# A change to a kernel

A Trainium2 kernel in raw Bass. Each change is traced through the code before it is run; then its result is given, and at the end why.

## The inputs

From the reference program:

~~~python
D_MODEL = 1024
BATCH = 1
SEQ = 128
DEPTH = 2
DEC_BATCH = 1
DEC_SEQ = 512
PAST_LEN = 128
GRID_W = 64
N_MIXERS = 2
N_ATTN_LAYERS = (DEPTH + N_MIXERS - 1) // N_MIXERS
N_SSD_LAYERS = DEPTH // N_MIXERS
N_HEADS = 16
N_KV_HEADS = 4
HEAD_DIM = D_MODEL // N_HEADS
KV_REP = N_HEADS // N_KV_HEADS
ROPE_THETA = 10000.0
Q_BLOCK = 128
SSD_EXPAND = 2
D_INNER = SSD_EXPAND * D_MODEL
SSD_HEAD_DIM = 64
SSD_HEADS = D_INNER // SSD_HEAD_DIM
SSD_GROUPS = 4
SSD_REP = SSD_HEADS // SSD_GROUPS
D_STATE = 128
D_CONV = 5
CHUNK = 128
CONV_DIM = D_INNER + 2 * SSD_GROUPS * D_STATE
IN_PROJ_DIM = D_INNER + CONV_DIM + 2 * SSD_HEADS
N_EXPERTS = 16
N_EXPERT_GROUPS = 4
EXPERTS_PER_GROUP = N_EXPERTS // N_EXPERT_GROUPS
TOP_K = 2
D_FF_EXPERT = D_MODEL // 4
EPS = 1e-6
kernel_name = "hybrid_gqa_ssd_moe_diffusion_step"
F32 = jnp.float32
~~~

The reference program's inputs, by name, type and shape:

~~~text
x_prompt: float32 [1, 128, 1024]
x_sample: float32 [1, 512, 1024]
c: float32 [1, 1024]
c_ctx: float32 [1024]
cache_k: float32 [1, 1, 128, 4, 64]
cache_v: float32 [1, 1, 128, 4, 64]
state_ssm: float32 [1, 1, 2, 32, 64, 128]
mod_w: float32 [2, 1024, 6144]
mod_b: float32 [2, 6144]
norm1_g: float32 [2, 1024]
norm2_g: float32 [2, 1024]
attn_w_qkv: float32 [1, 1024, 1536]
attn_q_norm_g: float32 [1, 64]
attn_k_norm_g: float32 [1, 64]
attn_w_o: float32 [1, 1024, 1024]
ssd_in_proj: float32 [1, 1024, 5184]
ssd_conv_w: float32 [1, 5, 3072]
ssd_conv_b: float32 [1, 3072]
ssd_dt_bias: float32 [1, 2, 32]
ssd_a_log: float32 [1, 2, 32]
ssd_d: float32 [1, 32]
ssd_norm_g: float32 [1, 2048]
ssd_out_proj: float32 [1, 2048, 1024]
router_w: float32 [1024, 16]
router_b: float32 [16]
expert_w_gate: float32 [2, 16, 1024, 256]
expert_w_up: float32 [2, 16, 1024, 256]
expert_w_down: float32 [2, 16, 256, 1024]
~~~

## The kernel

This version passes the check below. Parts that the changes do not touch are left out, as marked.

~~~python
import math
import numpy as np
import concourse.bass as bass
from concourse import mybir
from contextlib import ExitStack
F32 = mybir.dt.float32
I32 = mybir.dt.int32
U32 = mybir.dt.uint32
ALU = mybir.AluOpType
ACT = mybir.ActivationFunctionType
AX = mybir.AxisListType
P = 128
D = 1024
KD = D // P
SEQ, DEC = 128, 512
TOK = SEQ + DEC
NT = TOK // P
PAST = 128
GRID_W = 64
NH, NKV, HD = 16, 4, 64
QK = (NH + NKV) * HD
DI = 2048
SH, SG, SP, SN = 32, 4, 64, 128
HG = SH // SG
NE, NG, EG = 16, 4, 4
FF = D // 4
EPS = 1e-6
BASE, EXTRA = 96, 64
PACKS = NE * BASE // P
OVERS = 9
MAXX = 20
ROWS = NE * BASE + MAXX * EXTRA + 2 * P
PG = 1024
T_ID, T_UP, T_LOW, T_GT, T_LT, T_ONE = (i * P for i in range(6))
T_COS = 6 * P
T_SIN = T_COS + (NT - 1) * HD
T_IOTA = T_SIN + (NT - 1) * HD
T_TIE = T_IOTA + MAXX
T_SUM = T_TIE + NE
T_END = T_SUM + NE
# ... lines 41 to 43 left out
    for at, m in ((T_ID, r == c), (T_UP, r <= c), (T_LOW, r >= c), (T_GT, r > c), (T_LT, r < c), (T_ONE, r >= 0)):
# ... lines 45 to 47 left out
    pos = np.arange(DEC)
# ... lines 49 to 61 left out
        self.eng, self.sem, self.n = eng, sem, 0
# ... lines 63 to 66 left out
def backbone(nc, x_prompt, x_sample, c, c_ctx, cache_k, cache_v, state_ssm, mod_w, mod_b, norm1_g, norm2_g,
# ... lines 68 to 72 left out
    with ctx:
        def sb(name, shape, dt=F32):
            return ctx.enter_context(nc.sbuf_tensor(name, shape, dt))
        def sem(name):
            return ctx.enter_context(nc.semaphore(name))
# ... lines 78 to 80 left out
        tab = sb("tab", [P, T_END])
        ps = ctx.enter_context(nc.psum_tensor("ps", [P, 8, 512], F32))
        psf = ps[:, :, :].rearrange("p b n -> p (b n)")
        def page(at, n, parts=P):
            a = int(at * PG)
            return mem[0:parts, a:a + n]
        ident = tab[:, T_ID:T_ID + P]
        X = page(0, NT * D).rearrange("p (t n) -> p t n", t=NT)
        HT = page(5, KD * TOK).rearrange("p (k n) -> p k n", k=KD)
        WS = [page(10 + 4 * i, 4 * PG).rearrange("p (k n) -> p k n", k=KD) for i in range(3)]
        MB_ROWS = 3 * KD
# ... lines 92 to 104 left out
        WIDE = D + 16
# ... lines 106 to 138 left out
        def parts(s):
# ... lines 140 to 168 left out
        route = page(41, 2048)
# ... lines 170 to 173 left out
        score, biased, chosen, weighted = (cut(80 * i, NT, NE) for i in range(4))
        above, equal = cut(320, NT * NG, EG, EG), cut(640, NT * NG, EG, EG)
        place, spot, mine = (cut(960 + 80 * i, NT, NE) for i in range(3))
        gsum, gtop = cut(1200, NT, NG), cut(1220, NT, NG)
        count, tiles_of, upto, base = (cut(1240 + 16 * i, NE) for i in range(4))
        wsum, tot = cut(1304, NT), cut(1312, NT)
        steps = cut(1320, MAXX)
        pairs = cut(1960, 2, NT)
        full = cut(1360, NE, OVERS)
        ended = cut(1504, MAXX, NE)
# ... lines 184 to 191 stand in the diff
        XG = [page(43 + i * 33 / 32, WIDE) for i in range(2)]
        XGT = [page(45 + 1 / 16 + i, D).rearrange("p (k n) -> p k n", k=KD) for i in range(2)]
        YO = [page(47 + 1 / 16 + i, D) for i in range(2)]
        SG_, AC, AT = ([page(39 + 3 / 32 + 0.75 * i + 0.25 * j, FF) for i in range(2)] for j in range(3))
        GROW = [page(41 + i, D) for i in range(2)]
        RING = 5
        SURPLUS = (1, 2, 3, 4)
        HELD = [len(range(m, NE, RING)) for m in range(RING)]
        GUW = [[page(at, 4 * PG).rearrange("p (a k n) -> p a k n", a=2, k=KD) for at in order] for order in ((18, 22, 10, 14, 28), (22, 10, 18, 14, 28))]
        WD = [page(at, 2 * D).rearrange("p (k n) -> p k n", k=2) for at in (26, 5, 7, 36, 34)]
# ... lines 202 to 204 left out
        LT = page(43, 2 * P).rearrange("p (a n) -> p a n", a=2)
        PICK = page(9, NT * P).rearrange("p (t n) -> p t n", t=NT)
# ... lines 207 to 213 stand in the diff
        ys_d = nc.dram_tensor("slot_results", (ROWS + 1, D), F32, kind="Internal").ap()
        results = ys_d[1:1 + ROWS].rearrange("(a p) n -> a p n", p=P)
# ... lines 216 to 235 left out
        NGROWS = page(31, P, 2 * KD)
# ... lines 237 to 242 left out
        CWR = page(28, 3072, 6)
# ... lines 244 to 249 left out
        own = tab[:, T_COS:T_COS + NT * HG].rearrange("p (t h) -> p t h", t=NT)
# ... lines 251 to 256 left out
        s_part, s_partc = sem("s_part"), sem("s_partc")
# ... lines 258 to 260 left out
        s_mc, s_mt, s_mrow = sem("s_mc"), sem("s_mt"), sem("s_mrow")
        s_ms, s_mturn, s_mcols = sem("s_ms"), sem("s_mturn"), sem("s_mcols")
        s_apd, s_apa = sem("s_apd"), sem("s_apa")
        s_modst = sems("s_modst", 2)
        s_kv = sem("s_kv")
        s_mb = [sem("s_mb0"), sem("s_mb1"), s_kv, sem("s_mb3")]
        o_dve, o_act = sem("o_dve"), sem("o_act")
        s_sd = sem("s_sd")
# ... lines 269 to 276 stand in the diff
        o_u, o_cv, o_pv, o_y = sem("o_u"), sem("o_cv"), sem("o_pv"), sem("o_y")
        s_zero, s_rows = sem("s_zero"), sem("s_rows")
        s_ssdin, s_pre_pe, s_pre_act, s_pre_dve = (sem(n) for n in "s_ssdin s_pre_pe s_pre_act s_pre_dve".split())
        s_wz, s_less = sem("s_wz"), sem("s_less")
        s_bc, s_own = sem("s_bc"), sem("s_own")
        (s_wx, s_wbc, s_raw, s_ip, s_u, s_c0, s_cv, s_sl, s_tx, s_txe, s_rt, s_rte, s_xsd, s_st, s_ste, s_fs, s_cb,
         s_E, s_M, s_yd, s_yo, s_y, s_D) = (sem(n) for n in (
# ... lines 284 to 286 left out
        s_sub = sem("s_sub")
        s_cst = sem("s_cst")
        s_cq = sems("s_cq", 2)
        s_z, s_zs, s_yz, s_yq, s_ryv, s_ryd, s_yt, s_yte = (
            sem(n) for n in "s_z s_zs s_yz s_yq s_ryv s_ryd s_yt s_yte".split())
        s_op2, s_om, s_xadd, s_out, s_xy = sem("s_op2"), sem("s_om"), sem("s_xadd"), sem("s_out"), sem("s_xy")
        CONV_ORDER = [("x", 0), ("x", 1), ("bc", 0), ("bc", 1), ("x", 2), ("x", 3)]
        TURNS = [(0, 0), (1, 0), (2, 0), (0, 1), (1, 1), (3, 0), (2, 1), (4, 0), (3, 1), (4, 1)]
        UNITS = [(0, 1), (1, 4), (0, 2), (1, 3), (0, 3), (1, 2), (0, 0), (1, 0)]
# ... lines 296 to 302 stand in the diff
            return m
        ES = moe_sems()
        def pack_sems():
            m = {n: sem(f"s_p_{n}") for n in "xt xtc gu silu act at atc dn ycopy".split()}
            for n, count in (("lgu", RING), ("ldn", RING), ("lxg", 2), ("yst", 2)):
                m[n] = sems(f"s_p_{n}", count)
            return m
        PK = pack_sems()
        def turned_at(t, k):
            return (4 + t % 2) * 512 + k * P if k < 2 else (t % 2) * 1024 + (k - 2) * P
        def trips_of(eng, l):
            return eng.value_load(npi[0:1, l:l + 1], min_val=1, max_val=MAXTRIPS)
        def packs_done(eng, l):
            return 0 if l == 0 else eng.snap(trips_of(eng, 0) * 2 + PACKS)
# ... lines 317 to 327 left out
        def _(sp):
# ... lines 329 to 386 left out
            def expert_loads(l):
                pk, d0 = PK, packs_done(sp, l)
# ... lines 389 to 424 left out
                sp.wait_ge(s_partc, 3 * l + 3)
                load_down(3, 3)
                load_down(4, 4)
                for step in range(-2, PACKS):
                    for e in range(RING, NE):
                        if last_pack(e - RING) == step + 1:
                            sp.wait_ge(pk["gu"], d0 + (step + 2))
                            load_in(e, e % RING)
                    for e in range(RING, NE):
# ... lines 434 to 440 stand in the diff
                    later = sp.snap((i + 7) >> 3)
                    free = [sp.snap(i * 2 + d0 + (PACKS - 3 + m) + later * (2, 1, 1)[m]) for m in range(3)]
                    free.append(sp.snap(i * 2 + d0 + PACKS))
# ... lines 444 to 481 left out
            def bc_weights(g):
                sp.wait_ge(s_z, g * 5 + 1)
                for a in range(2):
# ... lines 485 to 491 stand in the diff
            sp.wait_ge(s_cst, 32)
# ... lines 493 to 524 left out
        def _(pe):
            for s in LED["pe"]:
                pe.sem_inc(s, 1)
            def fill(bank, n, c0=2 * P, w=2 * P):
                for _ in range(n):
                    nc.tensor.matmul(ps[:, bank, c0:c0 + w], ident, tab[:, T_COS:T_COS + w] if w > P else ident, start=True, stop=True)
            def norm_transpose(nn, t):
                n = nn * NT + t
                pe.wait_ge(s_h, n + 1)
                if n >= 2:
                    pe.wait_ge(s_hT, n - 1)
                if nn == 2 and t >= 2:
                    pe.wait_ge(s_apd, t + 5)
                for k in range(KD):
                    at = turned_at(t, k) if nn == 2 else (n % 2) * 1024 + k * P
                    last = nc.tensor.transpose(psf[:, at:at + P], H[:, t, k * P:(k + 1) * P], ident)
                last.then_inc(s_ht, 1)
# ... lines 542 to 586 left out
            def mod_chunk(w, n, bank, used):
                b = next(b for b, (n0, n1) in enumerate(BATCHES) if n0 <= n < n1)
                n0, n1 = BATCHES[b]
                at, c0 = 30 - 2 * (n - n0), 0 if bank == 7 else 2 * P
                first, final = (n0, n1 - 1) if b < 2 else (4, 7) if n < 8 else (n, n)
# ... lines 592 to 680 left out
            def scores(s):
# ... lines 682 to 686 left out
                for a in range(2):
                    half = slice(64 * a, 64 * a + 64)
# ... lines 689 to 716 left out
            def values(q, j):
# ... lines 718 to 725 left out
                first, final = (q < 2 or j == 0), j == 4
# ... lines 727 to 792 left out
            for t in range(NT):
# ... lines 794 to 803 left out
                                                start=(k == 0), stop=(k == KD - 1))
                last.then_inc(s_op, 1)
# ... lines 806 to 823 stand in the diff
                                                    start=(t == 0), stop=(t == NT - 1))
# ... lines 825 to 843 stand in the diff
                        if first and k == KD // 2:
                            pe.wait_ge(s_partc, 3 * l + 3)
                        for m, c, w in parts:
                            last = nc.tensor.matmul(ps[c:c + w, 2 + j, :], XGT[j][:, k, c:c + w], GUW[l][m][:, :, k, :],
                                                    start=(k == 0), stop=(k == KD - 1))
                    last.then_inc(pk["gu"], 1)
# ... lines 850 to 868 left out
                def ring(t):
                    parts = [(e % RING, c, w) for e, c, w in pack_parts(t)]
                    loads = [(e % RING, w0[e % RING] + (e // RING + 1)) for e in sorted({e for e, c, w in pack_parts(t)})]
                    return parts, loads
                w0 = [0] * RING if l == 0 else [pe.snap(trips_of(pe, 0) + HELD[m]) if m in SURPLUS else HELD[m] for m in range(RING)]
                dx = 2 * l
                r0 = [0, 0] if l == 0 else [pe.snap(trips_of(pe, 0) + PACKS // 2), pe.snap(trips_of(pe, 0) + (PACKS // 2 + 1))]
                first_rows()
                gate_up(d0, 0, *ring(0), first=True)
# ... lines 878 to 884 stand in the diff
                    if t + 1 < PACKS:
                        gate_up(d0 + (t + 1), (t + 1) % 2, *ring(t + 1))
# ... lines 887 to 893 stand in the diff
                    load = {m: pe.snap(i + w0[m] + (HELD[m] + 1)) for m in SURPLUS}
# ... lines 895 to 912 stand in the diff
                for k in range(KD):
                    last = nc.tensor.matmul(ps[:, 6, t * 64:(t + 1) * 64], HT[:, k, t * P:(t + 1) * P], WDT[:, k, :],
# ... lines 915 to 930 stand in the diff
                if i < 2 and g > 0:
# ... lines 932 to 976 left out
            for g in range(SG):
# ... lines 978 to 992 left out
                turned = 0
# ... lines 994 to 1075 left out
            def out_product(a, t, b):
# ... lines 1077 to 1082 left out
                if t == 0:
                    sem, count = ((s_wbc, 32 * SG + 16), (s_w[0], 16 * 16), (s_w[2], 16 * 12), (s_w[1], 16 * 7))[2 * a + b]
# ... lines 1085 to 1101 left out
            for t in range(NT):
                for b in range(2):
                    out_product(1, t, b)
                if t == 0:
# ... lines 1106 to 1111 stand in the diff
                act.sem_inc(s, 1)
            order = Order(act, o_act)
            def row_lengths(t):
# ... lines 1115 to 1119 left out
                nc.scalar.activation(ssq[:, t:t + 1], ssq[:, t:t + 1], ACT.Sqrt, scale=1.0 / D, bias=eps[:, :]).then_inc(s_sd, 1)
# ... lines 1121 to 1168 left out
            def cache_columns():
                act.wait_ge(s_tq, 16)
                act.wait_ge(s_zero, 4)
                for g in range(NKV):
                    for a in range(2):
                        half = slice(64 * a, 64 * a + 64)
                        last = nc.scalar.activation(KBD[g][half, a * P:(a + 1) * P], ps[half, 7, g * P:(g + 1) * P], ACT.Copy)
                last.then_inc(s_tqe, 1)
            def exponentials(s, a):
# ... lines 1178 to 1181 left out
                bank = 2 * (s % 2) + a
# ... lines 1183 to 1226 left out
            def second_norm(l):
                for t in range(NT + 1):
# ... lines 1229 to 1232 left out
                    if t < NT:
                        act.wait_ge(s_x1, l * NT + t + 1)
                        order(nc.scalar.activation(SQX, X[:, t, :], ACT.Square, accum_out=ssq[:, t:t + 1]))
                        nc.scalar.activation(ssq[:, t:t + 1], ssq[:, t:t + 1], ACT.Sqrt, scale=1.0 / D, bias=eps[:, :]).then_inc(s_sd, 1)
# ... lines 1237 to 1239 left out
            def moe(l):
                second_norm(l)
                act.wait_ge(ES["logit"], (l + 1) * NT)
                nc.scalar.activation(score, ps[:, 2, 0:NT * NE].rearrange("p (t e) -> p t e", t=NT), ACT.Sigmoid)\
# ... lines 1244 to 1253 stand in the diff
                        act.wait_ge(pk["xtc"], turned + (dx + 1))
                        act.dma_start(XG[j], slots[t]).then_inc(pk["lxg"][j], 16)
# ... lines 1256 to 1258 left out
                def act_out(t, j):
                    act.wait_ge(pk["at"], t + 1)
                    nc.scalar.activation(AT[j], ps[:, 4, 2 * j * P:2 * (j + 1) * P], ACT.Copy).then_inc(pk["atc"], 1)
                def result_out(t, j, pack):
                    act.wait_ge(pk["ycopy"], t + 1)
# ... lines 1264 to 1270 stand in the diff
                    last = nc.scalar.activation(XGT[0][:, at:at + KD // 2], psf[:, at * P:(at + KD // 2) * P]
                                                .rearrange("p (k n) -> p k n", k=KD // 2), ACT.Copy).then_inc(s_partc, 1)
                act.wait_ge(s_partc, 3 * l + 3)
                act.sem_inc(pk["xtc"], 1)
                gate(d0, 0)
                rows_out(d0 + 1, 1, 1)
                load_rows(3, 1, d0 + 1)
                for t in range(PACKS):
                    if 0 < t < PACKS - 1:
                        rows_out(d0 + (t + 2), t % 2, (t + 2) % 4)
                        load_rows(t + 4, t % 2, d0 + (t + 2))
                    act_out(d0 + t, t % 2)
                    if t + 1 < PACKS:
                        gate(d0 + (t + 1), (t + 1) % 2)
                    if t in (0, PACKS - 1):
# ... lines 1286 to 1292 stand in the diff
                    for j in range(2):
                        act.wait_ge(pk["xtc"], act.snap(i * 2 + d0 + (PACKS + j + dx + 1)))
                        act.dma_start(XG[j], slots[i * 2 + (PACKS + 2 + j)]).then_inc(pk["lxg"][j], 16)
                    for j in range(2):
                        gate(t[j], j)
# ... lines 1298 to 1304 stand in the diff
                    act.wait_ge(ES["x2"], t + 1)
                    order(nc.scalar.activation(SQY, X[:, t, :], ACT.Square, accum_out=ssq[:, t:t + 1]))
                    nc.scalar.activation(ssq[:, t:t + 1], ssq[:, t:t + 1], ACT.Sqrt, scale=1.0 / D, bias=eps[:, :]).then_inc(s_sd, 1)
                def columns(t):
                    act.wait_ge(s_ht, 2 * NT + t + 1)
                    cc = min(t, 1)
                    for k in range(2, KD):
                        at = turned_at(t, k)
# ... lines 1313 to 1443 left out
        def _(dve):
# ... lines 1445 to 1495 left out
            def factors(l, done, k0, k1):
                first = 2 * l * MB_ROWS
# ... lines 1498 to 1533 left out
            def turned(pair, u):
# ... lines 1535 to 1579 left out
            for t in range(NT):
# ... lines 1581 to 1594 left out
                if t == 0:
                    dve.wait_ge(s_qg, 2)
                if t >= 1:
                    dve.wait_ge(s_tq, 3 * t)
                    dve.wait_ge(s_qn, t + 1)
                    heads = QN.rearrange("p (h d) -> p h d", d=HD)
                    turned_k = T2[:, D:QK].rearrange("p (g d) -> p g d", d=HD)
                    order(nc.vector.tensor_tensor(QF.rearrange("p (h d) -> p h d", d=HD), heads[:, 0:NH],
# ... lines 1603 to 1609 stand in the diff
                else:
                    nc.vector.tensor_copy(QF, QN[:, 0:D])
                    nc.vector.tensor_copy(KOUT, QN[:, D:QK])
                    nc.vector.tensor_copy(KDUP, QN[:, D:QK].rearrange("p (g d) -> p g d", d=HD)
                                          .unsqueeze(2).to_broadcast([P, NKV, 2, HD])).then_inc(s_qf, 1)
# ... lines 1615 to 1627 left out
            def moe(l):
# ... lines 1629 to 1652 left out
                order(V_.tensor_tensor(ge, other, own, ALU.is_equal))
                order(V_.tensor_tensor(ge, ge, tie.to_broadcast([P, NT, NG, NG]), ALU.mult))
                order(V_.tensor_tensor(ga, ga, ge, ALU.add))
                order(V_.tensor_reduce(gtop, ga, AX.X, ALU.add))
# ... lines 1657 to 1663 stand in the diff
                order(V_.tensor_scalar(wsum[:, 0:1], wsum[:, 0:1], -1.0, None, ALU.mult))
                order(V_.tensor_tensor(weighted, weighted, wsum.unsqueeze(2).to_broadcast([P, NT, NE]), ALU.mult))
                order(V_.tensor_scalar(steps, tab[:, T_IOTA:T_IOTA + MAXX], float(EXTRA), float(BASE), ALU.mult, ALU.add))
# ... lines 1667 to 1673 stand in the diff
                                 upto_t[:, 0:NT - 1], ALU.add)
                V_.tensor_copy(place[:, 0], ps[:, 5, 0:NE])
                order(V_.tensor_tensor(full, upto_t[:, NT - 1].unsqueeze(2).to_broadcast([P, NE, OVERS]),
                                       steps[:, 0:OVERS].unsqueeze(1).to_broadcast([P, NE, OVERS]), ALU.is_gt))
                V_.tensor_scalar(mine, place, BASE - 0.5, None, ALU.is_gt)
# ... lines 1679 to 1698 left out
                V_.tensor_tensor(HX[:, :, D + 1], pairs[:, 0], pairs[:, 1], ALU.subtract).then_inc(ES["route"], 1)
                for t in range(NT):
                    V_.tensor_scalar(PICK[:, t], ROWNO, slotf[:, 0, t:t + 1], None, ALU.is_equal).then_inc(o_dve, 1)
                    order.n = order.n + 1
                dve.wait_ge(o_dve, order.n)
                for t in range(NT):
# ... lines 1705 to 1719 stand in the diff
                    dve.wait_ge(pk["silu"], t + 1)
                    V_.tensor_tensor(AC[j], ps[:, 2 + j, FF:2 * FF], SG_[j], ALU.mult).then_inc(pk["act"], 1)
                dx = 2 * l
                s0 = 0 if l == 0 else dve.snap(trips_of(dve, 0) + PACKS // 2)
                def factor_row(j, place, first_row):
# ... lines 1725 to 1731 left out
                def result(t, j, stores):
                    if not early(t):
# ... lines 1734 to 1739 stand in the diff
                dve.wait_ge(pk["xtc"], d0 + (dx + 2))
                factor_row(1, 1, P + 1.0)
                for t in range(PACKS):
# ... lines 1743 to 1753 stand in the diff
                    t = [dve.snap(i * 2 + d0 + (PACKS + j)) for j in range(2)]
                    def factors_done(k):
                        dve.wait_ge(ES["fac"], dve.snap(i * 6 + f0 + k))
                    for j in range(2):
                        dve.wait_ge(pk["xtc"], dve.snap(i * 2 + d0 + (PACKS + j + dx + 1)))
# ... lines 1759 to 1782 left out
                    for j in range(2):
                        activations(t[j], j)
# ... lines 1785 to 1795 stand in the diff
                    V_.tensor_scalar(H[:, t, :], X[:, t, :], ssq[:, t:t + 1], None, ALU.mult).then_inc(s_h, 1)
                def columns(t):
                    dve.wait_ge(s_ht, 2 * NT + t + 1)
                    cc = min(t, 1)
                    for k in range(2):
                        at = turned_at(t, k)
# ... lines 1802 to 1808 stand in the diff
                        scaled(t - 1)
                    if l == 0 and t >= 2:
# ... lines 1811 to 1816 stand in the diff
            bias = DTB.rearrange("p (d h) -> p d h", d=2).unsqueeze(1).to_broadcast([P, NT, 2, SH])
            order(V_.tensor_tensor(sp0, ps[:, 6, 0:320].rearrange("p (t d h) -> p t d h", t=NT, d=2), bias, ALU.add))
# ... lines 1819 to 1857 left out
            def rows_turned(n):
                t, b = TURNS[n]
                dve.wait_ge(s_yt, n + 1)
                V_.tensor_tensor(YT[b][:, :, t * P:(t + 1) * P],
                                 psf[:, (n % 2) * 1024:(n % 2) * 1024 + 1024].rearrange("p (k n) -> p k n", k=KD),
                                 NGT[:, b * KD:(b + 1) * KD].unsqueeze(2).to_broadcast([P, KD, P]), ALU.mult)\
                    .then_inc(s_yte, 1)
# ... lines 1865 to 1954 left out
        def _(pool):
# ... lines 1956 to 1981 left out
            for dst, m in ((SINK, 1), (SINQ, 0)):
                for a in range(2):
                    half = slice(a * HD // 2, (a + 1) * HD // 2)
# ... lines 1985 to 1994 left out
            pool.wait_ge(s_qg, 1)
            qv = QN.rearrange("p (h a d) -> p a h d", a=2, d=HD // 2)
            tv = T2.rearrange("p (h a d) -> p a h d", a=2, d=HD // 2)
            for t in range(1, NT):
                pool.wait_ge(s_qn, t + 1)
                if t >= 2:
                    pool.wait_ge(s_qf, t)
                for h0, h1, sin in ((NH, NH + NKV, SINK), (0, NH, SINQ)):
                    for a in range(2):
# ... lines 2004 to 2010 stand in the diff
            pool.wait_ge(s_qf, NT)
# ... lines 2012 to 2019 left out
            pool.dma_start(G, norm2_g[0].partition_broadcast(P)).then_inc(s_mb[1], 16)
# ... lines 2021 to 2027 stand in the diff
                    pool.wait_ge(s_h, nn * NT + t + 1)
# ... lines 2029 to 2049 stand in the diff
            last.then_inc(s_zero, 1)
            pool.wait_ge(s_zero, 5)
            pool.wait_ge(s_pre_dve, 5)
            pool.wait_ge(s_ssdin, 112)
            pool.wait_ge(s_ht, 3 * NT)
            for g in range(SG):
                heads = bass.ds(g * HG, HG)
                pool.wait_ge(s_sl, g * 6 + 5)
                P_.tensor_tensor(BC[:, 0:TOK], BT, CT, ALU.mult).then_inc(s_bc, 1)
# ... lines 2059 to 2110 left out
~~~

## The check

Each version is built for the chip and then run in the instruction-level simulator with its race detector on. The run must end, and the outputs must be finite and agree with the reference within bounds. A version can fail by a data race, a semaphore race, a deadlock, NaN or inf, wrong values, a read of memory that it has not written, or a refusal by the build. The simulator fills memory that was never written with NaN and refuses most reads of bytes that still belong to an earlier tile.

## Change 1, to the kernel above

~~~diff
--- before.py
+++ after.py
@@ -184,8 +184,10 @@
         first, shift = cut(1824, NE), cut(1840, NE)
         slotf = sb("slotf", [P, 2, NT])
         sloti = sb("sloti", [P, 2, NT], U32)
+        late, kept = (page(9.875, 64)[:, 16 * i:16 * i + 2 * NT].rearrange("p (a t) -> p a t", a=2) for i in (1, 2))
+        gati = page(9.875, 64)[:, 48:48 + 2 * NT].bitcast(U32).rearrange("p (a t) -> p a t", a=2)
         eotf, eoti = sb("eotf", [1, MAXX]), sb("eoti", [1, MAXX], I32)
-        npf, npi = sb("npf", [1, 1]), sb("npi", [1, 2], I32)
+        npf, npi = page(9.875, 1), sb("npi", [1, 2], I32)
         gates = page(40.75, 12).rearrange("p (a b) -> p a b", a=4)
         signed = page(40.8, 8)
         rowno = sb("rowno", [P, 1])
@@ -207,7 +209,8 @@
         ROWNO = page(9.75, P)
         def last_pack(e):
             return (BASE * (e + 1) - 1) // P
-        GY = [[page(34 + 2 * t + a, D) for a in range(2)] for t in range(NT)]
+        GY = [[page(18 + 2 * t + a, D) for a in range(2)] for t in range(NT)]
+        LATE = page(38.25, NT * P).rearrange("p (t n) -> p t n", t=NT)
         SQY = page(44 + 1 / 16, D)
         cum_d = nc.dram_tensor("cum_rows", (NT * 2 * SH, P), F32, kind="Internal").ap()
         xs_d = nc.dram_tensor("slot_rows", (ROWS + 1, WIDE), F32, kind="Internal").ap()
@@ -269,8 +272,8 @@
         s_h, s_ht, s_hT = sem("s_h"), sem("s_ht"), sem("s_hT")
         s_lt, s_ltc = sem("s_lt"), sem("s_ltc")
         s_gqk = sem("s_gqk")
-        s_qkv, s_sq, s_v, s_rsq, s_sdq, s_qn, s_qg, s_t2, s_qf, s_tq, s_tqe = (
-            sem(n) for n in "s_qkv s_sq s_v s_rsq s_sdq s_qn s_qg s_t2 s_qf s_tq s_tqe".split())
+        s_qkv, s_sq, s_v, s_rsq, s_sdq, s_qn, s_qg, s_qf, s_tq, s_tqe = (
+            sem(n) for n in "s_qkv s_sq s_v s_rsq s_sdq s_qn s_qg s_qf s_tq s_tqe".split())
         s_S, s_Sc, s_max, s_exp, s_T, s_ptd, s_pta, s_pv, s_oev, s_rx, s_rs, s_Scc = (
             sem(n) for n in "s_S s_Sc s_max s_exp s_T s_ptd s_pta s_pv s_oev s_rx s_rs s_Scc".split())
         s_op, s_opm, s_x1 = (sem(n) for n in "s_op s_opm s_x1".split())
@@ -296,7 +299,7 @@
         MASK = [T_UP, T_LOW]
         PAST_ = [T_GT, T_LT]
         def moe_sems():
-            names = "logit score route pos sc".split()
+            names = "logit score route sum add sc".split()
             m = {n: sem(f"s_e_{n}") for n in names}
             m["gat"] = sems("s_e_gat", NT)
             m["x2"], m["g0"], m["fac"] = sem("s_x2"), sem("s_g0"), sem("s_fac")
@@ -434,7 +437,7 @@
                         if last_pack(e - RING) == step:
                             sp.wait_ge(pk["dn"], d0 + (step + 1))
                             load_down(e, e % RING)
-                sp.wait_ge(ES["route"], 4 * l + 4)
+                sp.wait_ge(ES["route"], 6 * l + 4)
                 trips = trips_of(sp, l)
                 with sp.Fori(0, trips) as i:
                     e = [sp.value_load(eoti[0:1, bass.ds(sp.snap(i * 4 + m), 1)], min_val=0, max_val=NE - 1) for m in range(4)]
@@ -485,7 +488,7 @@
                     sp.dma_start(WBC[:, :, a * P:(a + 1) * P],
                                  ipv[:, :, 2 * DI + a * SG * SN:2 * DI + (a + 1) * SG * SN]
                                  .rearrange("p k (g n) -> g p k n", g=SG)[g]).then_inc(s_wbc, 16)
-            sp.wait_ge(ES["gat"][0], 32)
+            sp.wait_ge(ES["gat"][3], 32)
             x_weights(0)
             bc_weights(0)
             sp.wait_ge(s_pre_dve, 5)
@@ -806,18 +809,18 @@
                 behind(0, t)
             def moe(l):
                 fill(7, 11)
-                pe.wait_ge(ES["route"], 4 * l + 1)
+                pe.wait_ge(ES["route"], 6 * l + 1)
                 ones = tab[:, T_ONE:T_ONE + P]
                 before = tab[:, T_LT:T_LT + P]
                 flat = chosen.rearrange("p t e -> p (t e)")
                 nc.tensor.matmul(ps[:, 5, 0:NT * NE], before, flat, start=True, stop=True)
                 for a in range(NT):
                     last = nc.tensor.matmul(ps[:, 6, a * NE:NT * NE], ones, flat[:, 0:(NT - a) * NE], start=(a == 0), stop=(a == NT - 1))
-                last.then_inc(ES["pos"], 1)
+                last.then_inc(s_part, 1)
                 fill(7, 14)
                 pk, d0 = PK, packs_done(pe, l)
                 def first_rows():
-                    pe.wait_ge(ES["route"], 4 * l + 3)
+                    pe.wait_ge(ES["route"], 6 * l + 3)
                     for k in range(KD):
                         for t in range(NT):
                             last = nc.tensor.matmul(psf[:, k * P:(k + 1) * P], H[:, t, k * P:(k + 1) * P], PICK[:, t, :],
@@ -825,19 +828,20 @@
                         if k == KD // 2 - 1:
                             last.then_inc(s_part, 1)
                     last.then_inc(pk["xt"], 1)
-                def rows_turned(t, j, load):
+                def rows_turned(t, j, load, at=0):
                     pe.wait_ge(pk["lxg"][j], load * 16)
-                    pe.wait_ge(pk["xtc"], t + dx)
+                    if at == 0:
+                        pe.wait_ge(pk["xtc"], t + dx)
                     for k in range(KD):
-                        last = nc.tensor.transpose(psf[:, k * P:(k + 1) * P], XG[j][:, k * P:(k + 1) * P], ident)
+                        last = nc.tensor.transpose(psf[:, at + k * P:at + (k + 1) * P], XG[j][:, k * P:(k + 1) * P], ident)
                     last.then_inc(pk["xt"], 1)
-                def gate_up(t, j, parts, loads, first=False):
+                def gate_up(t, j, parts, loads, first=False, turned=None):
                     for m, load in loads:
                         pe.wait_ge(pk["lgu"][m], load * 32)
                     if first:
                         pe.wait_ge(s_partc, 3 * l + 2)
                     else:
-                        pe.wait_ge(pk["xtc"], t + (dx + 1))
+                        pe.wait_ge(pk["xtc"], (t if turned is None else turned) + (dx + 1))
                     if not early(t):
                         pe.wait_ge(pk["act"], t - 1)
                     for k in range(KD):
@@ -878,7 +882,16 @@
                 fill(7, 3)
                 pe.wait_ge(ES["sc"], 2 * NT * 16 * (l + 1))
                 rows_turned(d0 + 1, 1, r0[1] + 1)
+                def late_turned(t0, t1):
+                    for t in range(t0, t1):
+                        last = nc.tensor.transpose(ps[:, 7, (t - t0) * P:(t - t0 + 1) * P], PICK[:, t, :], ident)
                 for t in range(PACKS):
+                    if t == 4:
+                        pe.wait_ge(ES["route"], 6 * l + 6)
+                        late_turned(0, NT - 1)
+                    if t == 7:
+                        pe.wait_ge(pk["act"], d0 + 7)
+                        late_turned(NT - 1, NT)
                     if 0 < t < PACKS - 1:
                         rows_turned(d0 + (t + 2), t % 2, r0[t % 2] + ((t + 2) // 2 + t % 2))
                     act_turned(d0 + t, t % 2)
@@ -887,7 +900,7 @@
                     if t in (0, PACKS - 1):
                         rows_turned(d0 + (t + 2), t % 2, r0[t % 2] + ((t + 2) // 2 + t % 2))
                     down(d0 + t, t % 2, *ring(t))
-                pe.wait_ge(ES["route"], 4 * l + 4)
+                pe.wait_ge(ES["route"], 6 * l + 4)
                 trips = trips_of(pe, l)
                 with pe.Fori(0, trips) as i:
                     t = [pe.snap(i * 2 + d0 + PACKS), pe.snap(i * 2 + d0 + (PACKS + 1))]
@@ -895,18 +908,32 @@
                     halves = [([(SURPLUS[2 * j + r], 64 * r, 64) for r in range(2)],
                                [(m, load[m]) for m in SURPLUS[2 * j:2 * j + 2]]) for j in range(2)]
                     for j in range(2):
-                        gate_up(t[j], j, *halves[j])
+                        gate_up(t[j], j, *halves[j], turned=t[1])
                         fill(7, 1)
                         act_turned(t[j], j)
                         fill(7, 1)
                         down(t[j], j, *halves[j])
                     for j in range(2):
-                        rows_turned(pe.snap(i * 2 + d0 + (PACKS + 2 + j)), j, pe.snap(i + r0[j] + (PACKS // 2 + 1 + j)))
+                        rows_turned(pe.snap(i * 2 + d0 + (PACKS + 2 + j)), j, pe.snap(i + r0[j] + (PACKS // 2 + 1 + j)), j * 1024)
+            def last_results(l, t):
+                if t == 0:
+                    pe.wait_ge(PK["ycopy"], pe.snap(trips_of(pe, l) * 2 + packs_done(pe, l) + PACKS))
+                bank = (6, 0, 2, 6, 0 if l == 1 else 6)[t]
+                if t in (1, 2):
+                    pe.wait_ge(PK["xtc"], pe.snap(trips_of(pe, l) * 2 + packs_done(pe, l) + (PACKS + t + 2 * l)))
+                if t == 3:
+                    pe.wait_ge(ES["x2"], l * NT + 1)
+                if t == 4:
+                    pe.wait_ge(ES["x2"], l * NT + (2 if l == 1 else 4))
+                if l == 1:
+                    pe.wait_ge(ES["gat"][t], 64)
+                for n in range(2):
+                    half = slice(n * 512, (n + 1) * 512)
+                    last = nc.tensor.matmul(ps[:, bank + n, :], LATE[:, t, :], YO[1][:, half], start=True, stop=(l == 0))
+                    if l == 1:
+                        last = nc.tensor.matmul(ps[:, bank + n, :], ident, GY[t][1][:, half], start=False, stop=True)
+                last.then_inc(ES["add"], 1)
             moe(0)
-            pe.wait_ge(s_ssdin, 112)
-            for a in range(24):
-                last = nc.tensor.transpose(ps[:, 7, a * 6:(a + 1) * 6], CWR[0:6, a * P:(a + 1) * P], ident[0:6, 0:6])
-            nc.tensor.transpose(ps[:, 7, 144:160], NGROWS, ident[0:16, 0:16]).then_inc(s_pre_pe, 1)
             def step_product(t):
                 pe.wait_ge(s_hT, 2 * NT + t + 1)
                 pe.wait_ge(s_apd, t + 7)
@@ -915,16 +942,26 @@
                                             start=(k == 0), stop=(k == KD - 1))
                 if t == NT - 1:
                     last.then_inc(s_pre_pe, 1)
-            fill(6, 7, 320, 192)
-            pe.wait_ge(ES["gat"][0], 32)
-            fill(6, 19, 320, 192)
-            for t in range(NT):
-                if t >= 1:
-                    fill(6, 9 if t == 1 else 2, 320, 192)
-                norm_transpose(2, t)
-                if t >= 1:
-                    step_product(t - 1)
-            step_product(NT - 1)
+            for t in range(3):
+                last_results(0, t)
+            pe.wait_ge(ES["x2"], 2)
+            norm_transpose(2, 0)
+            last_results(0, 3)
+            pe.wait_ge(ES["x2"], 3)
+            norm_transpose(2, 1)
+            last_results(0, 4)
+            norm_transpose(2, 2)
+            pe.wait_ge(ES["x2"], NT)
+            pe.wait_ge(s_ssdin, 112)
+            for a in range(24):
+                last = nc.tensor.transpose(ps[:, 7, a * 6:(a + 1) * 6], CWR[0:6, a * P:(a + 1) * P], ident[0:6, 0:6])
+            nc.tensor.transpose(ps[:, 7, 144:160], NGROWS, ident[0:16, 0:16]).then_inc(s_pre_pe, 1)
+            step_product(0)
+            norm_transpose(2, 3)
+            step_product(1)
+            norm_transpose(2, 4)
+            for t in range(2, NT):
+                step_product(t)
             def conv_input(g, i):
                 if i == 0:
                     pe.wait_ge(s_wx, g * 16 + 16)
@@ -1106,6 +1143,8 @@
                     pe.wait_ge(s_yte, 2 * NT)
                 behind(1, t)
             moe(1)
+            for t in range(NT):
+                last_results(1, t)
         @block.scalar
         def _(act):
             for s in LED["act"]:
@@ -1244,10 +1283,10 @@
                     .then_inc(ES["score"], 1)
                 pk, d0 = PK, packs_done(act, l)
                 dx = 2 * l
-                def rows_out(t, j, place):
+                def rows_out(t, j, place, at=0):
                     act.wait_ge(pk["xt"], t + (dx + 1))
                     nc.scalar.activation(gates[:, place, :], XG[j][:, D:D + 3], ACT.Copy)
-                    nc.scalar.activation(XGT[j], psf[:, 0:1024].rearrange("p (k n) -> p k n", k=KD), ACT.Copy)\
+                    nc.scalar.activation(XGT[j], psf[:, at:at + 1024].rearrange("p (k n) -> p k n", k=KD), ACT.Copy)\
                         .then_inc(pk["xtc"], 1)
                 def load_rows(t, j, turned):
                     if t < PACKS + 2:
@@ -1264,7 +1303,7 @@
                     act.dma_start(results[pack], YO[j]).then_inc(pk["yst"][j], 16)
                 for half in range(2):
                     if half == 0:
-                        act.wait_ge(s_part, l + 2)
+                        act.wait_ge(s_part, 2 * l + 3)
                     else:
                         act.wait_ge(pk["xt"], d0 + (dx + 1))
                     at = half * KD // 2
@@ -1286,7 +1325,7 @@
                         rows_out(d0 + (t + 2), t % 2, (t + 2) % 4)
                         load_rows(t + 4, t % 2, d0 + (t + 2))
                     result_out(d0 + t, t % 2, t)
-                act.wait_ge(ES["route"], 4 * l + 4)
+                act.wait_ge(ES["route"], 6 * l + 4)
                 trips = trips_of(act, l)
                 with act.Fori(0, trips) as i:
                     t = [act.snap(i * 2 + d0 + PACKS), act.snap(i * 2 + d0 + (PACKS + 1))]
@@ -1298,7 +1337,7 @@
                         act_out(t[j], j)
                         result_out(t[j], j, i * 2 + (PACKS + j))
                     for j in range(2):
-                        rows_out(act.snap(i * 2 + d0 + (PACKS + 2 + j)), j, j)
+                        rows_out(act.snap(i * 2 + d0 + (PACKS + 2 + j)), j, j, j * 1024)
                 nc.scalar.activation(ssq[:, 6:7], eps[:, :], ACT.Sqrt).then_inc(s_partc, 1)
                 act.wait_ge(s_partc, 3 * l + 4)
                 def square(t):
@@ -1603,7 +1642,7 @@
                                                   COSQ[:, t - 1, :].unsqueeze(1).to_broadcast([P, NH, HD]), ALU.mult))
                     order(nc.vector.tensor_tensor(KDUP[:, :, 0, :], heads[:, NH:],
                                                   COSK[:, t - 1, :].unsqueeze(1).to_broadcast([P, NKV, HD]), ALU.mult))
-                    dve.wait_ge(s_t2, t)
+                    dve.wait_ge(s_qg, 2 + t)
                     nc.vector.tensor_tensor(QF, QF, T2[:, 0:D], ALU.add)
                     nc.vector.tensor_tensor(KDUP[:, :, 1, :], KDUP[:, :, 0, :], turned_k, ALU.add)
                     nc.vector.tensor_tensor(KDUP[:, :, 0, :], KDUP[:, :, 0, :], turned_k, ALU.add).then_inc(s_qf, 1)
@@ -1657,7 +1696,7 @@
                 order(V_.tensor_scalar(gtop, gtop, 0.5, None, ALU.is_lt))
                 gt = gtop.rearrange("p t g -> p (t g)").unsqueeze(2).to_broadcast([P, NT * NG, EG])
                 V_.tensor_tensor(cv, cv, gt, ALU.mult).then_inc(ES["route"], 1)
-                dve.wait_ge(ES["route"], 4 * l + 1)
+                dve.wait_ge(ES["route"], 6 * l + 1)
                 order(V_.tensor_tensor(weighted, chosen, score, ALU.mult))
                 order(V_.tensor_reduce(wsum, weighted, AX.X, ALU.add))
                 order(V_.reciprocal(wsum, wsum))
@@ -1667,7 +1706,7 @@
                 order(V_.tensor_scalar(first, tab[:, T_IOTA:T_IOTA + NE], float(BASE), 1.0, ALU.mult, ALU.add))
                 ones = tab[:, T_ONE:T_ONE + P]
                 order(V_.tensor_tensor_scan(ROWNO, ones, ones, 0.0, ALU.mult, ALU.add))
-                dve.wait_ge(ES["pos"], l + 1)
+                dve.wait_ge(s_part, 2 * l + 2)
                 upto_t = cut(1880, NT, NE)
                 order(V_.tensor_copy(upto_t, ps[:, 6, 0:NT * NE].rearrange("p (t e) -> p t e", t=NT)))
                 V_.tensor_tensor(place[:, 1:NT], ps[:, 5, NE:NT * NE].rearrange("p (t e) -> p t e", t=NT - 1),
@@ -1705,15 +1744,21 @@
                     last = V_.scalar_tensor_tensor(PICK[:, t], ROWNO, slotf[:, 1, t:t + 1], PICK[:, t],
                                                    op0=ALU.is_equal, op1=ALU.add)
                 last.then_inc(ES["route"], 1)
-                order(V_.tensor_scalar(steps[0:1, :], tab[0:1, T_IOTA:T_IOTA + MAXX], 4.0, None, ALU.mult))
-                order(V_.tensor_scalar(steps[0:1, :], steps[0:1, :], upto[0:1, NE - 1:NE], None, ALU.is_lt))
-                order(V_.tensor_reduce(npf[:, :], steps[0:1, :], AX.X, ALU.add))
-                V_.tensor_scalar(npi[:, l:l + 1], npf[:, :], 1.0, None, ALU.max)
+                order(V_.tensor_scalar(steps, tab[:, T_IOTA:T_IOTA + MAXX], 4.0, None, ALU.mult))
+                order(V_.tensor_scalar(steps, steps, upto[:, NE - 1:NE], None, ALU.is_lt))
+                order(V_.tensor_reduce(npf[:, :], steps, AX.X, ALU.add))
+                V_.tensor_scalar(npi[:, l:l + 1], npf[0:1, :], 1.0, None, ALU.max)
                 order(V_.tensor_tensor(ended[0:1], upto[0:1].unsqueeze(1).to_broadcast([1, MAXX, NE]),
                                        tab[0:1, T_IOTA:T_IOTA + MAXX].unsqueeze(2).to_broadcast([1, MAXX, NE]), ALU.is_le))
                 order(V_.tensor_reduce(eotf[:, :], ended[0:1], AX.X, ALU.add))
                 order(V_.tensor_scalar(eotf[:, :], eotf[:, :], NE - 1.0, None, ALU.min))
                 V_.tensor_copy(eoti[:, :], eotf[:, :]).then_inc(ES["route"], 1)
+                order(V_.tensor_scalar(npf[:, :], npf[:, :], 1.0, None, ALU.max))
+                order(V_.tensor_scalar(npf[:, :], npf[:, :], 2.0 * P, float((PACKS - 1) * P), ALU.mult, ALU.add))
+                order(V_.tensor_scalar(late[:, :, :], slotf[:, :, :], npf[:, :], None, ALU.subtract))
+                order(V_.tensor_scalar(kept[:, :, :], late[:, :, :], 0.5, None, ALU.is_lt))
+                order(V_.tensor_tensor(kept[:, :, :], kept[:, :, :], slotf[:, :, :], ALU.mult))
+                V_.tensor_copy(gati[:, :, :], kept[:, :, :]).then_inc(ES["route"], 1)
                 pk, d0 = PK, packs_done(dve, l)
                 order(V_.tensor_reduce(rowno[:, :], tab[:, T_GT:T_GT + P], AX.X, ALU.add))
                 def activations(t, j):
@@ -1734,6 +1779,19 @@
                         dve.wait_ge(pk["yst"][j], stores * 16)
                     dve.wait_ge(pk["dn"], t + 1)
                     V_.tensor_tensor(YO[j], psf[:, 5 * 512:5 * 512 + D], GROW[j], ALU.mult).then_inc(pk["ycopy"], 1)
+                def late_picks():
+                    for t in range(NT):
+                        V_.tensor_scalar(PICK[:, t], ROWNO, late[:, 0, t:t + 1], None, ALU.is_equal).then_inc(o_dve, 1)
+                        order.n = order.n + 1
+                    dve.wait_ge(o_dve, order.n)
+                    for t in range(NT):
+                        last = V_.scalar_tensor_tensor(PICK[:, t], ROWNO, late[:, 1, t:t + 1], PICK[:, t],
+                                                       op0=ALU.is_equal, op1=ALU.add)
+                    last.then_inc(ES["route"], 1)
+                def late_out(t0, t1):
+                    if t0 == 0:
+                        dve.wait_ge(ES["sc"], 2 * NT * 16 * (l + 1))
+                    V_.tensor_copy(LATE[:, t0:t1, :], ps[:, 7, 0:(t1 - t0) * P].rearrange("p (t n) -> p t n", t=t1 - t0))
                 activations(d0, 0)
                 dve.wait_ge(ES["g0"], 16 * (l + 1))
                 factor_row(0, 0, 1.0)
@@ -1743,11 +1801,15 @@
                     if t + 1 < PACKS:
                         activations(d0 + (t + 1), (t + 1) % 2)
                     result(d0 + t, t % 2, s0 + t // 2)
+                    if t == 2:
+                        late_picks()
+                    if t in (4, 7):
+                        late_out(*((0, NT - 1) if t == 4 else (NT - 1, NT)))
                     if t + 2 < PACKS:
                         dve.wait_ge(pk["ycopy"], d0 + (t + 1))
                         dve.wait_ge(pk["xtc"], d0 + (t + 2 + dx + 1))
                         factor_row(t % 2, (t + 2) % 4, (t + 2) * P + 1.0)
-                dve.wait_ge(ES["route"], 4 * l + 4)
+                dve.wait_ge(ES["route"], 6 * l + 4)
                 trips = trips_of(dve, l)
                 f0 = 0 if l == 0 else dve.snap(trips_of(dve, 0) * 6)
                 with dve.Fori(0, trips) as i:
@@ -1785,11 +1847,16 @@
                         result(t[j], j, dve.snap(i + s0 + PACKS // 2))
                     V_.tensor_scalar(rowno[:, :], rowno[:, :], 2.0 * P, None, ALU.add).then_inc(ES["fac"], 1)
                     factors_done(6)
+                def gathered(t):
+                    if l == 0:
+                        dve.wait_ge(ES["sum"], t + 1)
+                    else:
+                        dve.wait_ge(ES["gat"][t], 64)
+                    order(V_.tensor_tensor(X[:, t, :], X[:, t, :], GY[t][0], ALU.add))
                 def combine(t):
-                    a, b = GY[t]
-                    dve.wait_ge(ES["gat"][t], 32 * (l + 1))
-                    order(V_.tensor_tensor(X[:, t, :], X[:, t, :], a, ALU.add))
-                    V_.tensor_tensor(X[:, t, :], X[:, t, :], b, ALU.add).then_inc(ES["x2"], 1)
+                    bank = (6, 0, 2, 6, 0 if l == 1 else 6)[t]
+                    dve.wait_ge(ES["add"], l * NT + t + 1)
+                    V_.tensor_tensor(X[:, t, :], X[:, t, :], psf[:, bank * 512:bank * 512 + D], ALU.add).then_inc(ES["x2"], 1)
                 def scaled(t):
                     dve.wait_ge(s_sd, 2 * NT + t + 1)
                     order(V_.reciprocal(ssq[:, t:t + 1], ssq[:, t:t + 1]))
@@ -1802,7 +1869,10 @@
                         last = V_.tensor_scalar(HT[:, k, t * P:(t + 1) * P], psf[:, at:at + P], AB[:, 1, 0, cc, k:k + 1],
                                                 AB[:, 1, 1, cc, k:k + 1], ALU.mult, ALU.add)
                     last.then_inc(s_apd, 1)
+                gathered(0)
                 for t in range(NT + (2 if l == 0 else 0)):
+                    if t + 1 < NT:
+                        gathered(t + 1)
                     if t < NT:
                         combine(t)
                     if l == 0 and 1 <= t <= NT:
@@ -1811,6 +1881,7 @@
                         columns(t - 2)
             moe(0)
             V_ = nc.vector
+            dve.wait_ge(PK["yst"][1], dve.snap(trips_of(dve, 0) * 16 + PACKS // 2 * 16))
             dve.wait_ge(s_pre_pe, 2)
             dve.wait_ge(s_ssdin, 112)
             dve.wait_ge(s_pre_act, 1)
@@ -2004,7 +2075,7 @@
                         half = slice(a * HD // 2, (a + 1) * HD // 2)
                         last = nc.gpsimd.tensor_tensor(tv[:, a, h0:h1], qv[:, 1 - a, h0:h1],
                                                        sin[:, t - 1, half].unsqueeze(1).to_broadcast([P, h1 - h0, HD // 2]), ALU.mult)
-                last.then_inc(s_t2, 1)
+                last.then_inc(s_qg, 1)
             pool.wait_ge(s_qf, 1)
             pool.dma_start(new_k[0, 0].rearrange("p g d -> p (g d)"), KOUT).then_inc(s_out, 16)
             pool.dma_start(new_v[0, 0].rearrange("p g d -> p (g d)"), V[:, 0, :]).then_inc(s_out, 16)
@@ -2021,7 +2092,7 @@
             store_modulation(2, 4, 2)
             def moe(l):
                 nn = 2 * l + 1
-                pool.wait_ge(ES["route"], 4 * l + 2)
+                pool.wait_ge(ES["route"], 6 * l + 2)
                 if l == 0:
                     pool.wait_ge(s_rows, 16 * (1 + 12 + 24 + 2))
                 for t in range(NT):
@@ -2029,21 +2100,23 @@
                     for a in range(2):
                         pool.indirect_dma_start(xs_d, bass.IndirectOffsetOnAxis(ap=sloti[:, a, t:t + 1], axis=0),
                                                 HX[:, t, :], None).then_inc(ES["sc"], 16)
-                pool.wait_ge(ES["route"], 4 * l + 4)
+                pool.wait_ge(ES["route"], 6 * l + 4)
                 trips = trips_of(pool, l)
                 y0 = PACKS // 2 if l == 0 else trips_of(pool, 0) + PACKS
+                pool.wait_ge(ES["route"], 6 * l + 5)
                 for j in range(2):
-                    pool.wait_ge(PK["yst"][j], (trips + y0) * 16)
+                    pool.wait_ge(PK["yst"][j], (trips + (y0 - j)) * 16)
                 nc.gpsimd.tensor_tensor(mark[:, :], mark[:, :], mark[:, :], ALU.add)
                 pool.wait_ge(ES["sc"], 2 * NT * 16 * (l + 1))
                 for t in range(NT):
-                    if t == 3:
-                        pool.wait_ge(s_partc, 3 * l + 4)
                     for a in range(2):
-                        pool.indirect_dma_start(GY[t][a], None, ys_d, bass.IndirectOffsetOnAxis(ap=sloti[:, a, t:t + 1], axis=0))\
+                        pool.indirect_dma_start(GY[t][a], None, ys_d, bass.IndirectOffsetOnAxis(ap=gati[:, a, t:t + 1], axis=0))\
                             .then_inc(ES["gat"][t], 16)
             moe(0)
             P_ = nc.gpsimd
+            for t in range(NT):
+                pool.wait_ge(ES["gat"][t], 32)
+                P_.tensor_tensor(GY[t][0], GY[t][0], GY[t][1], ALU.add).then_inc(ES["sum"], 1)
             pool.wait_ge(s_h, 3 * NT)
             for i in range(2):
                 last = P_.memset(U[i], 0.0)
~~~

### Trace

1. Hunks in order.
- `late, kept, gati` and `npf` go to columns 10112..10175 (page 9.875).
- `GY` moves to pages 18..27. New `LATE` takes page 38.25..38.875.
- `s_t2` and `pos` go. `sum` and `add` come.
- `route` stride 4 becomes 6. SP waits `gat[3]` in place of `gat[0]`.
- PE: `pos` becomes `s_part`; `rows_turned`/`gate_up` get `at`/`turned`; `late_turned` uses bank 7; `last_results` uses banks 6-7, 0-1, 2-3; the third norm is reordered.
- ACT: `rows_out` gets `at`, and `s_part` waits become `2*l+3`.
- DVE: `late`, `gati`, `late_picks`, `late_out`, `gathered`, new `combine`, and a wait on `yst[1]`.
- Pool: `s_qg` replaces `s_t2`; gathers use `gati` and start one store earlier; GY adds are new.

2. Semaphore counts. `route` per layer: chosen 1, HX 2, PICK 3, eoti 4, gati 5, late_picks 6. All come from DVE, and every wait uses `6*l+k`. For `s_part`, the old ACT wait `l + 2` means a base of 1. Now layer 0 gives 2 (counts matmul) and 3 (half rows), and layer 1 gives 4 and 5. DVE waits 2, 4 and ACT waits 3, 5, so these match. Two names leave and two come, so the number of semaphores does not grow.

3. `s_qg`: base 2 (`dve.wait_ge(s_qg, 2)` at t=0), then Pool adds one per t, and DVE waits `2 + t` for t=1..4, giving 3..6. Could Pool's new increment stand in for a base one? The makers of the base counts are in left-out lines. The printed Pool code waits for 1 before its loop. Left open.

4. The threshold. `npf` = 256·trips + 1408 = 128·(11 + 2·trips), and the last pack has index 11 + 2·trips. Slots are 1-based, so `late` is 1..128 for last-pack rows and at most 0 otherwise. `kept` is 1 for the rest, and `gati` is the slot or 0. `ROWNO` scans 1..128, so the picks match. Column ranges: npf 0, late 16..25, kept 32..41, gati 48..57, with no overlap. Each step is behind `order`. `upto` is now read on all partitions; its ones-matmul source fills all of them, though its last lines are left out.

5. Who overwrites column 10112 on? WD ends at page 9 and ROWNO ends at 10112. HT with k=7, t=4 covers 10112..10239. It is written in the third norm after `s_ht` of tile 4, which needs `scaled(4)`, after `gathered(4)`, after `sum` 5, after `gat[4]`. The offsets have been used by then. Closed. In each layer the logits that read HT finish before `score`, before these writes.

6. Gather index 0 reads `ys_d` row 0, while `results = ys_d[1:1 + ROWS]` never covers it. Who writes row 0? The diff adds no write. `pool.wait_ge(s_rows, 16 * (1 + 12 + 24 + 2))` shows 39 DMAs. ROWS = 1536 + 1280 + 256 = 3072 = 24·128, so 24 fits xs_d, and 12 + 1 + 2 leave room for ys_d and single rows. The targets are left out, so no fault can be charged; this is the main open risk. If unwritten, it would give NaN.

7. Gather start. Pool waits `yst[0] >= (trips + y0)*16` and `yst[1] >= (trips + y0 - 1)*16`. Totals for layer 0 are 6 + trips each. Only the last pack's store may be in flight. Can partial counts of that store meet the wait? `result` has DVE wait for `yst[j]` of the previous store before writing YO[j], so the next store is issued only when the count is already full. The rows gathered exclude the last pack's, so DRAM bytes are disjoint. The scatters into `xs_d` are also mutually unwaited, on rows that differ.

8. GY pages 18..27 against weights. Layer 0: ring 0 (18), ring 1 (22), WD[0] (26). Layer 1: ring 2 (18), ring 0 (22), WD[0]. The last pack, j=1, uses rings 3 and 4: pages 14 and 28, WD 36 and 34. Rings 1 and 2 serve j=0, whose gate_up precedes `ycopy` and `yst[0]`. No overlap with the last pack.

9. SP's `gat[3] >= 32` no longer implies the last pack is finished. Where does `x_weights(0)` write? Its body and target are left out. `bc_weights(0)` waits `s_z >= 1`. The CWR load into pages 28..30 is left out too. Left open.

10. Bank 7. PE at t=4 waits route 6; DVE gives it after `result(2)`, so there is no cycle. DVE's `late_picks` does not overwrite PICK ahead of its old readers on PE: `first_rows` precedes `dn` 3. Four transposes fill columns 0..511. DVE `late_out` at t=4 follows `result(d0+4)`, whose `dn` is behind the transposes on PE. At t=7 PE waits `act >= d0+7`, i.e. `activations(d0+6)`, issued in DVE's t=5, after the first copy. The trips' `fill(7, 1)` follows a gate_up waiting for `act` of pack 10 (DVE t=9), after the second copy. The printed loop has no fill; `act_turned` and `down` are left out.

11. `rows_turned(..., 1024)` writes banks 2-3 without an xtc wait. Their readers are silu and the multiply; PE has already passed `down(t[1])`, which needs AT, which needs AC. The next trip's gate_up waits `t[1] + dx + 1`, which includes the j=1 `rows_out`. Banks 0-1 for j=0 are free by the same wait. Closed.

12. `last_results`. t=0 waits the total `ycopy`, freeing banks 5-6 and making YO[1] valid. t=1 waits xtc d0+2·trips+PACKS+1+2l, the final j=0 `rows_out` on banks 0-1; t=2 waits one more, for banks 2-3. t=3 waits `combine(0)`. t=4 waits `combine(3)` in layer 0 (bank 6) or `combine(1)` in layer 1 (bank 0). LATE is slot by token, so LATE.T @ YO gives token rows. Layer 1 adds GY[t][1] through ident after `gat[t] >= 64`, with start=False right after the start=True matmul in that bank. `combine` has one PSUM input.

13. Third-norm order. PE: lr0..lr2, x2>=2, nt0 (banks 4, 0-1), lr3, x2>=3, nt1 (5, 2-3), lr4 (x2>=4), nt2. DVE: t=1 `combine(1)`, `scaled(0)`; t=2 `combine(2)`, `scaled(1)`, `columns(0)` needs nt0; t=3 `combine(3)` needs lr3, `columns(1)` needs nt1; t=4 `combine(4)` needs lr4, `columns(2)` needs nt2, which needs `scaled(2)` from t=3. Then x2=5 frees banks 6-7 for CWR and `step_product`; nt3 feeds DVE t=5. No cycle.

14. LATE and YO[1] lifetime. `late_out` waits `sc`, so the scatters out of HX have landed. Third-norm H writes begin after `combine(0)`; tile 4's follows `combine(4)`, hence lr4. DVE's new wait `yst[1]` >= 16·trips + 96 guards the last store before SSD buffers. Pool's `memset(U)` waits `s_h` 15, after all adds. Unfilled slots would need finite YO; the same rows were computed and stored before.

15. Weighing. All printed counts, banks and lifetimes close. The riskiest new accesses are the gather from row 0 and SP's early weight load; neither is shown faulty, since their targets are left out. For the new in-SBUF tail, the line that closes it is the `ycopy` wait in `last_results`. The forecast is a pass, with NaN from row 0 as the leading alternative.

Verdict before the run: it passes the check (chance of passing: 64 in 100).

### Result

The version failed with a semaphore race.

~~~text
SemaphoreRace: The program ends on core 0 but no engine of the core is ordered after these semaphore increments. Wait for each on core 0 before the program ends (a plain Pool drain also waits for Pool's own DMAs):
  semaphore $254 s_p_yst1: Activation (I-9007) (incremented it to 224)
~~~

## Trying a fix

The message says that `s_p_yst1`, raised to 224 by an Activation instruction, ends with no engine ordered behind that increment. 224 is 14 stores. Each layer issues `PACKS // 2` = 6 plus its trips on `yst[1]`, so both layers ran one trip, and the fourteenth is layer 1's last store of YO[1]. The former Pool wait, `(trips + y0) * 16`, gave 224; `y0 - j` stops at 208. DVE's new wait covers only layer 0's 112, and no `result` in layer 1 waits for the fourteenth store. Reading YO[1] through `last_results` does not wait for its store. The repair needs a full wait in layer 1. Pool can make it after issuing the gathers, where `trips` and `y0` already exist, keeping the early gather start. `yst[0]` keeps its full count.

~~~diff
--- before.py
+++ after.py
@@ -2113,4 +2113,6 @@
                         pool.indirect_dma_start(GY[t][a], None, ys_d, bass.IndirectOffsetOnAxis(ap=gati[:, a, t:t + 1], axis=0))\
                             .then_inc(ES["gat"][t], 16)
+                if l == 1:
+                    pool.wait_ge(PK["yst"][1], (trips + y0) * 16)
             moe(0)
             P_ = nc.gpsimd
~~~

Pool now ends layer 1 behind all 224 increments. The store depends on `ycopy` and ACT, not on anything Pool issues after the gathers, so the wait adds no cycle. It takes no semaphore or memory and repeats an expression that Pool already uses. The message lists only this semaphore, and the program reached its end. What remains is a value error hidden behind the race, such as row 0 or the left-out weight loads; that risk looks small. Chance of passing: 90 in 100.

The patched version passed the check.

The run confirms that the check passes once layer 1 has a full wait; the patched version was not run on a chip. The patch cures the fault, since Pool really ends behind the last store. It keeps the early gather start, and in layer 1 only what Pool does after its gathers waits longer. PE could hold a wait for the same count after its `last_results(1, t)` loop; that was not run.

## Why change 1 failed

The deciding rule comes from the message: each DMA's semaphore increment needs some engine ordered after it before the program ends. Before the change, Pool's wait for the full total on both buffers, placed ahead of the gathers, met that rule in each layer.

In the printed code nobody reads that stored pack afterwards and `YO[1]` is not rewritten, so this run's output looks unharmed. Whether a late increment can disturb a later execution was not run.

The trace in hindsight. Step 7 was incomplete. It found "Only the last pack's store may be in flight", checked that DRAM rows and partial counts were safe, and stopped. It gave totals for layer 0 only and never asked who waits for that store. Step 14 found the layer 0 answer, "DVE's new wait `yst[1]` >= 16·trips + 96", and did not look for its twin after `moe(1)`. Step 15 was false where it declared that all printed counts, banks and lifetimes close: the count of layer 1's last store on `yst[1]` did not.

The printed code pointed to it: the new wait stands between `moe(0)` and the SSD part and uses `trips_of(dve, 0)` alone, and after `moe(1)` the PE block has only `last_results`. What the other engines do after `moe(1)` is largely left out; the message settles that none of them is ordered behind the last store.

Step 6 ranked an unwritten row 0 as the leading risk. The patched version gathers with the same `gati` and passes, so in this run that row was either finite or not gathered.

To carry over. When a change lowers or removes a wait on a DMA's semaphore, check that some engine is still ordered after every increment of it before the program ends. A later wait that counts the increment is enough, on any engine of the core and in a later layer too, so look above all at the last layer, which has no later one. A store whose data nobody reads still needs some engine ordered after its increment under this check.
